# A change to a kernel

A Trainium2 kernel in Tile for eight cores. Each change is traced through the code before it is run; then its result is given, and at the end why.

## The reference

~~~python
import jax, jax.numpy as jnp
from jax import lax
import numpy as np
D_MODEL = 2048
BATCH = 1
SEQ = 256
DEPTH = 2
EPS = 1e-6
N_EVEN = (DEPTH + 1) // 2
N_ODD = DEPTH // 2
D_CONV = D_MODEL // 2
D_POOL = D_MODEL - D_CONV
CONV_WIDTH = 31
POOL_WINDOWS = (2, 4, 8, 16)
POOL_GROUPS = len(POOL_WINDOWS)
POOL_GROUP_DIM = D_POOL // POOL_GROUPS
D_IN = 2 * D_CONV + D_POOL
FOURIER_GROUPS = 8
FOURIER_GROUP_DIM = D_MODEL // FOURIER_GROUPS
D_FF = 4 * D_MODEL
PLE_DIM = 256
kernel_name = "hybrid_conv_pool_fourier_encoder"
def rms_norm(x, g):
    x32 = x.astype(jnp.float32)
    y = x32 * lax.rsqrt(jnp.mean(x32 * x32, axis=-1, keepdims=True) + EPS)
    return (y * g.astype(jnp.float32)).astype(x.dtype)
def layer_norm(x, g, b):
    x32 = x.astype(jnp.float32)
    mu = jnp.mean(x32, axis=-1, keepdims=True)
    xc = x32 - mu
    y = xc * lax.rsqrt(jnp.mean(xc * xc, axis=-1, keepdims=True) + EPS)
    return (y * g.astype(jnp.float32) + b.astype(jnp.float32)).astype(x.dtype)
def conformer_conv(u, conv_w, conv_b, ln_g, ln_b):
    a, gate = jnp.split(u, 2, axis=-1)
    v = a * jax.nn.sigmoid(gate)
    half = CONV_WIDTH // 2
    v = lax.conv_general_dilated(
        v, conv_w[:, None, :], window_strides=(1,), padding=[(half, half)],
        dimension_numbers=("NWC", "WIO", "NWC"), feature_group_count=D_CONV) + conv_b
    return jax.nn.silu(layer_norm(v, ln_g, ln_b))
def multiscale_pool(u, pool_w, pool_scale):
    b, s, _ = u.shape
    ug = u.reshape(b, s, POOL_GROUPS, POOL_GROUP_DIM)
    ug32 = ug.astype(jnp.float32)
    cs = jnp.concatenate([jnp.zeros((b, 1, POOL_GROUPS, POOL_GROUP_DIM), jnp.float32),
                          jnp.cumsum(ug32, axis=1)], axis=1)
    t = np.arange(s)
    means = []
    for gi, win in enumerate(POOL_WINDOWS):
        lo = np.clip(t - win // 2, 0, s - 1)
        hi = np.clip(t + win // 2 - 1, 0, s - 1) + 1
        cnt = (hi - lo).astype(np.float32)[None, :, None]
        csg = cs[:, :, gi]
        means.append((csg[:, hi] - csg[:, lo]) / cnt)
    mixed = (jnp.stack(means, axis=2) - ug32).astype(u.dtype)
    y = jnp.einsum("bsgc,gcd->bsgd", mixed, pool_w).reshape(b, s, D_POOL)
    return y * pool_scale
def fourier_mix(h):
    b, s, d = h.shape
    hg = h.reshape(b, s, FOURIER_GROUPS, FOURIER_GROUP_DIM).astype(jnp.float32)
    f = jnp.fft.fftn(hg, axes=(1, 3), norm="ortho").real
    return f.reshape(b, s, d).astype(h.dtype)
def setup_float32(seed: int = 0) -> dict:
    key = jax.random.key(0)
    ks = iter(jax.random.split(key, 32))
    def w(shape, fan_in):
        return jax.random.normal(next(ks), shape, jnp.float32) * (fan_in ** -0.5)
    def gain(shape):
        return 1.0 + 0.1 * jax.random.normal(next(ks), shape, jnp.float32)
    def small(shape):
        return 0.02 * jax.random.normal(next(ks), shape, jnp.float32)
    return {
        "x": jax.random.normal(next(ks), (BATCH, SEQ, D_MODEL), jnp.float32),
        "p": jax.random.normal(next(ks), (DEPTH, BATCH, SEQ, PLE_DIM), jnp.float32),
        "ev_norm": gain((N_EVEN, D_MODEL)),
        "ev_w_in": w((N_EVEN, D_MODEL, D_IN), D_MODEL),
        "ev_conv_w": w((N_EVEN, CONV_WIDTH, D_CONV), CONV_WIDTH),
        "ev_conv_b": small((N_EVEN, D_CONV)),
        "ev_ln_g": gain((N_EVEN, D_CONV)),
        "ev_ln_b": small((N_EVEN, D_CONV)),
        "ev_pool_w": w((N_EVEN, POOL_GROUPS, POOL_GROUP_DIM, POOL_GROUP_DIM), POOL_GROUP_DIM),
        "ev_pool_scale": gain((N_EVEN, D_POOL)),
        "ev_w_out": w((N_EVEN, D_CONV + D_POOL, D_MODEL), D_CONV + D_POOL),
        "od_norm": gain((N_ODD, D_MODEL)),
        "od_w_out": w((N_ODD, D_MODEL, D_MODEL), D_MODEL),
        "mlp_norm": gain((DEPTH, D_MODEL)),
        "mlp_w1": w((DEPTH, D_MODEL, D_FF), D_MODEL),
        "mlp_w2": w((DEPTH, D_FF, D_MODEL), D_FF),
        "ple_norm": gain((DEPTH, D_MODEL)),
        "ple_w_gate": w((DEPTH, D_MODEL, D_MODEL), D_MODEL),
        "ple_w_proj": w((DEPTH, PLE_DIM, D_MODEL), PLE_DIM),
        "final_norm": gain((D_MODEL,)),
    }
def reference_float32(x, p, ev_norm, ev_w_in, ev_conv_w, ev_conv_b, ev_ln_g, ev_ln_b,
              ev_pool_w, ev_pool_scale, ev_w_out, od_norm, od_w_out,
              mlp_norm, mlp_w1, mlp_w2, ple_norm, ple_w_gate, ple_w_proj, final_norm):
    for i in range(DEPTH):
        j = i // 2
        if i % 2 == 0:
            h = rms_norm(x, ev_norm[j])
            u = h @ ev_w_in[j]
            y_conv = conformer_conv(u[..., :2 * D_CONV], ev_conv_w[j], ev_conv_b[j],
                                    ev_ln_g[j], ev_ln_b[j])
            y_pool = multiscale_pool(u[..., 2 * D_CONV:], ev_pool_w[j], ev_pool_scale[j])
            x = x + jnp.concatenate([y_conv, y_pool], axis=-1) @ ev_w_out[j]
        else:
            h = rms_norm(x, od_norm[j])
            x = x + fourier_mix(h) @ od_w_out[j]
        h = rms_norm(x, mlp_norm[i])
        x = x + jnp.square(jax.nn.relu(h @ mlp_w1[i])) @ mlp_w2[i]
        g = jax.nn.sigmoid(rms_norm(x, ple_norm[i]) @ ple_w_gate[i])
        x = x + g * (p[i] @ ple_w_proj[i])
    return rms_norm(x, final_norm)
_drawn_inputs = setup_float32
def setup_float32(seed=0):
    import zlib
    import numpy as np
    out = dict(_drawn_inputs(seed))
    spreads = {}
    factors = {'ev_conv_b': 4.056, 'ev_ln_b': 7.707, 'ple_norm': 3.903}
    for name, (base, spread) in spreads.items():
        noise = np.random.default_rng([zlib.crc32(name.encode()), seed]).standard_normal(out[name].shape)
        drawn = base * np.exp(spread * noise) if base else spread * noise
        out[name] = __import__('jax').numpy.asarray(drawn.astype(out[name].dtype))
    for name, factor in factors.items():
        out[name] = (out[name] * factor).astype(out[name].dtype)
    return out
def setup_inputs():
    return {k: jnp.asarray(v).astype(jnp.bfloat16) for k, v in setup_float32(0).items()}
def reference(**inputs):
    out = reference_float32(**{k: v.astype(jnp.float32) for k, v in inputs.items()})
    return jax.tree.map(lambda v: v.astype(jnp.bfloat16), out)
~~~

## The kernel

This version passes the check below.

~~~python
import numpy as np
import concourse.bass as bass
from concourse.masks import make_identity
from concourse import mybir
A = mybir.AluOpType
F = mybir.ActivationFunctionType
X = mybir.AxisListType.X
BF = mybir.dt.bfloat16
F32 = mybir.dt.float32
ALL = ("core_a", "core_b", "hbm")
GROUPS = [list(range(8))]
EPS = 1e-6
WINDOWS = (2, 4, 8, 16)
RT = 2048 ** -0.5
def input_shard_spec():
    return {
        "x": (None, None, ALL),
        "ev_norm": (None, ALL),
        "ev_w_in": (None, ALL, None),
        "ev_conv_w": (None, None, ALL),
        "ev_conv_b": (None, ALL),
        "ev_ln_g": (None, ALL),
        "ev_ln_b": (None, ALL),
        "ev_w_out": (None, None, ALL),
        "od_norm": (None, ALL),
        "od_w_out": (None, None, ALL),
        "mlp_norm": (None, ALL),
        "mlp_w1": (None, None, ALL),
        "mlp_w2": (None, ALL, None),
        "ple_norm": (None, ALL),
        "ple_w_gate": (None, None, ALL),
        "ple_w_proj": (None, None, ALL),
        "final_norm": (ALL,),
    }
def _bands():
    t = np.arange(256)
    out = np.zeros((8, 128, 2, 2, 256), np.float32)
    for c in range(8):
        win = WINDOWS[c // 2]
        lo = np.clip(t - win // 2, 0, 255)
        hi = np.clip(t + win // 2 - 1, 0, 255) + 1
        b = ((t[:, None] >= lo[None, :]) & (t[:, None] < hi[None, :])).astype(np.float32)
        b = b / (hi - lo)[None, :].astype(np.float32) - np.eye(256, dtype=np.float32)
        out[c, :, :, 0, :] = b.reshape(2, 128, 256).transpose(1, 0, 2)
    return out
def _bf16(a):
    import ml_dtypes
    return a.astype(ml_dtypes.bfloat16)
def kernel(tc, ins, outs):
    nc = tc.nc
    out = outs[0]
    pid = nc.sync.partition_id()
    V, S, P, T = nc.vector, nc.scalar, nc.gpsimd, nc.tensor
    band = _bands()
    hi = _bf16(band[:, :, :, 0, :])
    lo = _bf16(band[:, :, :, 0, :] - hi.astype(np.float32))
    band_d = nc.inline_tensor(np.ascontiguousarray(np.stack([hi, lo], axis=3)), name="band")
    n = np.arange(256)
    ang = 2 * np.pi * np.outer(n, n) / 256
    cs, sn = np.cos(ang) / 16, np.sin(ang) / 16
    dft_np = np.concatenate([cs, sn], axis=1).reshape(2, 128, 512).transpose(1, 0, 2)
    dft_d = nc.inline_tensor(_bf16(np.ascontiguousarray(dft_np)), name="dft")
    import contextlib
    with contextlib.ExitStack() as stack:
        pool = lambda nm, **k: stack.enter_context(tc.sbuf_pool(name=nm, bufs=1, **k))
        cst = pool("cst")
        wts = pool("wts")
        com = pool("com")
        tmp = stack.enter_context(tc.sbuf_pool(name="tmp", bufs=6))
        pacc = stack.enter_context(tc.psum_pool(name="pacc", bufs=1))
        psm = stack.enter_context(tc.psum_pool(name="psm", bufs=1))
        pwm = stack.enter_context(tc.psum_pool(name="pwm", bufs=1))
        import itertools
        turn_acc, turn_sm = itertools.cycle(range(4)), itertools.cycle(range(3))
        def acc(shape, nm="acc", dt=F32):
            return pacc.tile(shape, dt, name=nm, tag=f"acc{next(turn_acc)}")
        def sm(shape, nm="sm", dt=F32):
            return psm.tile(shape, dt, name=nm, tag=f"sm{next(turn_sm)}")
        early_cm = tc.sbuf_pool(name="early", bufs=1)
        early = early_cm.__enter__()
        stack.enter_context(tc.manual_schedule(engines={mybir.EngineType.PE, mybir.EngineType.Pool, mybir.EngineType.SP, mybir.EngineType.DVE, mybir.EngineType.Activation}))
        chain = []
        held = []
        depth = [3]
        def ld(dst, src, free=False):
            i = nc.sync.dma_start(out=dst, in_=src)
            while held:
                tc.add_manual_dep(i.ins, held.pop().ins.name, mybir.DependencyInfo(mybir.DependencyClass.Sync, mybir.DependencyReason.DATA), reason="load after an exchange")
            if len(chain) >= depth[0] and not free:
                tc.add_manual_dep(i.ins, chain[-depth[0]].ins.name, mybir.DependencyInfo(mybir.DependencyClass.Sync, mybir.DependencyReason.DATA), reason="few loads in flight")
            chain.append(i)
            return i
        idb = cst.tile([128, 128], BF, name="idb")
        xt = early.tile([128, 2, 256], BF, name="xt")
        nc.sync.dma_start(out=xt[:], in_=ins["x"][0].rearrange("(t p) n -> p t n", p=128))
        rowC = early.tile([31, 128], BF, name="rowC")
        rowA = early.tile([2, 128], BF, name="rowA")
        kp = lambda ap: ap.rearrange("(k p) -> k p", p=128)
        nc.scalar.dma_start(out=rowA[:], in_=kp(ins["ev_norm"][0]))
        nc.scalar.dma_start(out=rowC[0:31], in_=ins["ev_conv_w"][0])
        win = early.tile([128, 2, 3072], BF, name="win")
        rows = early.tile([21, 128], BF, name="rows")
        LNG, LNB, ODN, MLN, PLN, PSC, CVB = 0, 1, 2, 4, 8, 12, 20
        rowsrc = [(rows[LNG:LNG + 1], ins["ev_ln_g"][:, :]), (rows[LNB:LNB + 1], ins["ev_ln_b"][:, :]),
                  (rows[ODN:ODN + 2], kp(ins["od_norm"][0])), (rows[MLN:MLN + 4], kp(ins["mlp_norm"][:, :].flatten())),
                  (rows[PLN:PLN + 4], kp(ins["ple_norm"][:, :].flatten())), (rows[PSC:PSC + 8], kp(ins["ev_pool_scale"][0])), (rows[CVB:CVB + 1], ins["ev_conv_b"][:, :])]
        for q in (4, 5, 2, 3, 0, 1):
            ld(win[:, :, q * 512:(q + 1) * 512], ins["ev_w_in"][0, :, q * 512:(q + 1) * 512].rearrange("(k p) n -> p k n", p=128), free=True)
        bnd = early.tile([128, 2, 2, 256], BF, name="bnd")
        ld(bnd[:], band_d[bass.ds(pid, 1)].rearrange("o p k h n -> p (o k) h n"), free=True)
        for dst, src in rowsrc:
            nc.sync.dma_start(out=dst, in_=src)
        RX = [com.tile([128, 2, 8, 128], BF, name=f"RX{t}") for t in range(2)]
        RR = [com.tile([128, 2, 8, 128], BF, name=f"RR{t}") for t in range(2)]
        RY = [com.tile([128, 2, 8, 128], BF, name=f"RY{t}") for t in range(2)]
        RS0 = com.tile([128, 9, 2], F32, name="RS0")
        RLN = [com.tile([128, 9, 2], F32, name=f"RLN{t}") for t in range(2)]
        def small(nm):
            return [com.tile([128, 9, 1], F32, name=f"{nm}{t}") for t in range(2)]
        RSS, RS2, RS3, RS4 = [com.tile([128, 9, 2], F32, name=f"RSA{i}") for i in range(2)], [small("RSB"), small("RSB1")], small("RSC"), small("RSD")
        flat = lambda ts: [x[:] for x in ts]
        wide = lambda tl: tl[:].rearrange("p a r n -> p (a r n)").rearrange("p (r f) -> p r f", r=8)
        shared = flat(RX + RR + RY + [RS0] + RLN + RSS + RS2[0] + RS2[1] + RS3 + RS4)
        cc = stack.enter_context(tc.collective(replica_groups=GROUPS, shared_outs=shared, sems=56))
        sems = iter(cc.sems)
        def bc(dst, src):
            sem = next(sems)
            cc.remote_dma_broadcast_einops(dst, src, remote_sem=sem, repeat="R p f -> S p R f")
            cc.wait_inc(sem, 16, acquire=[dst])
        pair = []
        def bc2(dst, src):
            pair.append((dst, next(sems) if not pair else pair[0][1]))
            cc.remote_dma_broadcast_einops(dst, src, remote_sem=pair[0][1], repeat="R p f -> S p R f")
            if len(pair) == 2:
                cc.wait_inc(pair[0][1], 32, acquire=[d for d, _ in pair])
                pair.clear()
        def a2a(dst, src):
            sem = next(sems)
            cc.remote_dma_broadcast_einops(dst, src, remote_sem=sem, rearrange="R p S f -> S p R f")
            cc.wait_inc(sem, 16, acquire=[dst])
        wz = cst.tile([128, 512], BF, name="wz")
        V.memset(wz[:], 0.0)
        make_identity(nc, idb[:])
        mhalf = cst.tile([128, 2], F32, name="mhalf")
        V.memset(mhalf[:], -0.5)
        warm = cst.tile([128, 1], F32, name="warm")
        S.activation(warm[:], mhalf[:, 0:1], F.Sigmoid)
        oneb = cst.tile([128, 256], BF, name="oneb")
        V.memset(oneb[:], 1.0)
        vp = early.tile([128, 286], BF, name="vp")
        V.memset(vp[:], 0.0)
        for x in [RS0] + RSS + RS2[0] + RS2[1] + RS3 + RS4:
            V.memset(x[:, 8], EPS)
        for x in RLN:
            V.memset(x[:, 8, 0:1], 0.0)
            V.memset(x[:, 8, 1:2], EPS)
        pw = pwm.tile([128, 512], F32, name="pw")
        def keep(n):
            for _ in range(n):
                T.matmul(pw[:], wz[:, 0:128], wz[:], start=True, stop=True)
        keep(4)
        idf = cst.tile([128, 128], F32, name="idf")
        vecC = early.tile([128, 33], F32, name="vecC")
        vec = cst.tile([128, 21], F32, name="vec")
        def col(i):
            return vec[:, i:i + 1]
        def rsqrt(dst, src):
            P.tensor_tensor(dst, src, mhalf[:, 0:src.shape[1]], A.pow)
        def diag_pair(v):
            hi = tmp.tile([128, 128], BF, name="dgh", tag="dgh")
            lo = tmp.tile([128, 128], BF, name="dgl", tag="dgl")
            V.tensor_scalar(hi[:], idb[:], v, None, A.mult)
            V.scalar_tensor_tensor(lo[:], idf[:], v, hi[:], A.mult, A.subtract)
            return hi, lo
        def spread_mm(ps, pair):
            for j in range(2):
                T.matmul(ps, oneb[:, 0:128], pair[j][:], start=(j == 0), stop=(j == 1))
        def spread(v, nm, pl=cst):
            pair = diag_pair(v)
            def rest():
                ps = sm([128, 128], "sp")
                spread_mm(ps[:], pair)
                o = pl.tile([128, 128], F32, name=nm)
                V.tensor_copy(o[:], ps[:])
                return o
            return rest
        xr = cst.tile([128, 2, 2, 128], F32, name="xr")
        pva = sm([128, 2], "pva", BF)
        T.transpose(pva[:], rowA[:], idb[0:2, 0:2])
        V.tensor_copy(vecC[:, 31:33], pva[:])
        px = [acc([128, 256], "px", BF) for k in range(2)]
        for k in range(2):
            for t in range(2):
                T.transpose(px[k][:, t * 128:(t + 1) * 128], xt[:, t, k * 128:(k + 1) * 128], idb[:])
        keep(1)
        hT = early.tile([128, 2, 256], BF, name="hT")
        S.mul(hT[:, 0], px[0][:], vecC[:, 31:32])
        V.tensor_scalar(hT[:, 1], px[1][:], vecC[:, 32:33], None, A.mult)
        xTb = early.tile([128, 2, 256], BF, name="xTb")
        for k in range(2):
            V.tensor_copy(xTb[:, k], px[k][:])
        ss0 = com.tile([128, 2], F32, name="ss0")
        sqj = early.tile([128, 2, 256], BF, name="sqj")
        for t in range(2):
            S.activation(sqj[:, t], xt[:, t], F.Square, scale=RT, accum_out=ss0[:, t:t + 1])
        bc(RS0[:, 0:8], ss0[:])
        id32 = early.tile([128, 32], BF, name="id32")
        diag = early.tile([128, 32, 32], BF, name="diag")
        def diags(e, b, n):
            e.tensor_tensor(diag[:, b:b + n], id32[:].unsqueeze(1).broadcast_to([128, n, 32]), vecC[:, b:b + n].unsqueeze(2).broadcast_to([128, n, 32]), A.mult)
        def part_T(j, nm, mid=None):
            snd = early.tile([128, 8, 256], BF, name=nm)
            for b in range(0, 8, 2):
                ps = acc([128, 2, 256], "pin")
                for i in range(2):
                    for k in range(2):
                        c0 = j * 1024 + (b + i) * 128
                        T.matmul(ps[:, i], win[:, k, c0:c0 + 128], hT[:, k], start=(k == 0), stop=(k == 1))
                last = (S.copy if b % 4 else V.tensor_copy)(snd[:, b:b + 2], ps[:])
                if mid and b == 2:
                    mid()
            return snd, last
        def gather(src, nm):
            ps = acc([128, 256], nm)
            first = None
            for r in range(8):
                i = T.matmul(ps[:], idb[:], src[:, r], start=(r == 0), stop=(r == 7))
                first = first or i
            return ps, first
        RA, RG, RP, RM = wide(RX[0]), wide(RX[1]), wide(RY[0]), wide(RY[1])
        RC = [RR[0][:, t] for t in range(2)]
        plw = early.tile([128, 8, 256], BF, name="plw")
        wout = wts.tile([128, 16, 256], BF, name="wout", tag="wo")
        w1_0 = wts.tile([128, 4, 16, 256], BF, name="w1_0", tag="bigA")
        def load_wout(h, n=4):
            ld(wout[:, n * h:n * h + n], ins["ev_w_out"][0, n * h * 128:(h + 1) * n * 128].rearrange("(k p) n -> p k n", p=128))
        def load_w1(i, w, q0, q1):
            for q in range(q0, q1):
                m, k0 = q // 4, q % 4 * 4
                ld(w[:, m, k0:k0 + 4], ins["mlp_w1"][i, k0 * 128:(k0 + 4) * 128, m * 256:m * 256 + 256].rearrange("(k p) n -> p k n", p=128))
        mx = early.tile([128, 256], BF, name="mx")
        spp = early.tile([128, 8, 2, 128], BF, name="spp")
        for h in range(2):
            for t in range(2):
                ps = acc([128, 4, 128], "pip")
                for k in range(2):
                    T.matmul(ps[:].rearrange("p s n -> p (s n)"), hT[:, k, t * 128:(t + 1) * 128], win[:, k, 2048 + h * 512:2048 + h * 512 + 512], start=(k == 0), stop=(k == 1))
                if h == 0 and t == 0:
                    pv0 = sm([128, 31], "pv0", BF)
                    T.transpose(pv0[:], rowC[:], idb[0:31, 0:31])
                    V.tensor_copy(vecC[:, 0:31], pv0[:])
                (S.copy if t else V.tensor_copy)(spp[:, 4 * h:4 * h + 4, t, :], ps[:])
                if h == 0 and t == 0:
                    V.tensor_reduce(id32[:], idb[:].rearrange("p (g c) -> p c g", g=4), X, A.max)
                    diags(V, 0, 8)
                    diags(P, 8, 4)
        a2a(RP, spp[:].rearrange("p s t n -> p s (t n)"))
        s0 = tmp.tile([128, 2], F32, name="s0", tag="s")
        V.tensor_reduce(s0[:], RS0[:].rearrange("p r f -> p f r"), X, A.add)
        r0 = cst.tile([128, 2], F32, name="r0")
        rsqrt(r0[:], s0[:])
        V.tensor_copy(idf[:], idb[:])
        sgt, last = part_T(1, "sgt")
        a2a(RG, sgt[:])
        diags(P, 24, 7)
        diags(P, 12, 4)
        pairs = [diag_pair(r0[:, 0:1])]
        sa, last = part_T(0, "sa", lambda: pairs.append(diag_pair(r0[:, 1:2])))
        a2a(RA, sa[:])
        held.append(last)
        for h in range(2):
            ld(plw[:, 4 * h:4 * h + 4], ins["ev_pool_w"][0, 2 * h:2 * h + 2].rearrange("g (k p) n -> p (g k) n", p=128))
        r0b = early.tile([128, 256], F32, name="r0b")
        pr0 = sm([128, 256], "pr0")
        for t in range(2):
            spread_mm(pr0[:, t * 128:(t + 1) * 128], pairs[t])
        S.copy(r0b[:], pr0[:])
        diags(V, 16, 8)
        pu, _ = gather(RP, "pu")
        ub = early.tile([128, 2, 128], BF, name="ub")
        for t in range(2):
            V.tensor_scalar(ub[:, t], pu[:, t * 128:(t + 1) * 128], r0[:, t:t + 1], None, A.mult)
        pg, _ = gather(RG, "pg")
        gg = early.tile([128, 256], F32, name="gg")
        sg = early.tile([128, 256], F32, name="sg")
        V.tensor_tensor(gg[:], pg[:], r0b[:], A.mult)
        S.activation(sg[:], gg[:], F.Sigmoid)
        pv = sm([128, 21], "pv", BF)
        T.transpose(pv[:], rows[:], idb[0:21, 0:21])
        V.tensor_copy(vec[:], pv[:])
        V.tensor_scalar(diag[:, 31], id32[:], col(CVB), None, A.mult)
        V.tensor_tensor(sg[:], sg[:], r0b[:], A.mult)
        pm = acc([128, 256], "pm")
        for tt in range(2):
            for h in range(2):
                T.matmul(pm[:], ub[:, tt], bnd[:, tt, h], start=(tt == 0 and h == 0), stop=(tt == 1 and h == 1))
        held.append(S.copy(mx[:], pm[:]))
        load_wout(2)
        load_wout(3)
        bc(RM, mx[:])
        pa, _ = gather(RA, "pa")
        for b, e in ((0, 144), (144, 256)):
            V.tensor_tensor(vp[:, 15 + b:15 + e], pa[:, b:e], sg[:, b:e], A.mult)
        lst = com.tile([128, 4], F32, name="lst")
        vc = early.tile([128, 2, 128], F32, name="vc")
        cps = [acc([128, 256], "pcv") for g in range(4)]
        for j in range(32):
            for g in range(4):
                s, c = slice(32 * g, 32 * g + 32), 32 * ((g + j) % 4)
                T.matmul(cps[g][c:c + 32], diag[s, j], vp[s, j:j + 256] if j < 31 else oneb[s], start=j < 4, stop=j >= 28)
        cs = early.tile([128, 4, 256], BF, name="cs")
        for t in range(2):
            for g in range(4):
                (S.copy if g < 2 else V.tensor_copy)(cs[:, g, t * 128:(t + 1) * 128], cps[g][:, t * 128:(t + 1) * 128])
        def conv(t):
            pc = sm([128, 128], "pc")
            for g in range(4):
                T.matmul(pc[:, 32 * g:32 * g + 32], cs[:, g, t * 128:(t + 1) * 128], id32[:], start=True, stop=True)
            S.activation(vc[:, t], pc[:], F.Copy, accum_out=lst[:, 2 * t:2 * t + 1])
            vs = tmp.tile([128, 128], F32, name="vs", tag="m")
            return S.activation(vs[:], pc[:], F.Square, scale=1.0 / 32, accum_out=lst[:, 2 * t + 1:2 * t + 2])
        ln = [{} for t in range(2)]
        def ln_stats(t):
            d = ln[t]
            tot = tmp.tile([128, 2], F32, name="tot", tag="s")
            V.tensor_reduce(tot[:], RLN[t][:].rearrange("p r f -> p f r"), X, A.add)
            mu2 = tmp.tile([128, 1], F32, name="mu2", tag="s")
            V.scalar_tensor_tensor(mu2[:], tot[:, 0:1], -1.0 / 1024 ** 2, tot[:, 0:1], A.mult, A.mult)
            var = tmp.tile([128, 1], F32, name="var", tag="s")
            V.tensor_scalar(var[:], mu2[:], tot[:, 1:2], EPS, A.add, A.max)
            d["var"] = var
            d["mu"] = com.tile([128, 1], F32, name=f"lmu{t}")
            V.tensor_scalar(d["mu"][:], tot[:, 0:1], 1.0 / 1024, None, A.mult)
        def ln_rs(t):
            d = ln[t]
            d["rs"] = com.tile([128, 1], F32, name=f"lrs{t}")
            rsqrt(d["rs"][:], d["var"][:])
        def ln_zn(t):
            zn = ln[t]["zn"] = tmp.tile([128, 128], F32, name="zn", tag="m")
            V.tensor_scalar(zn[:], vc[:, t], ln[t]["mu"][:], ln[t]["rs"][:], A.subtract, A.mult)
        def ln_a(t):
            pz = sm([128, 128], "pz")
            T.transpose(pz[:], ln[t]["zn"][:], idf[:])
            za = ln[t]["za"] = tmp.tile([128, 128], F32, name="za", tag="m")
            V.tensor_scalar(za[:], pz[:], col(LNG), col(LNB), A.mult, A.add)
            zs = ln[t]["zs"] = tmp.tile([128, 128], F32, name="zs", tag="m")
            S.activation(zs[:], za[:], F.Sigmoid)
        def ln_b(t):
            i = V.tensor_tensor(yc[:, t], ln[t]["za"][:], ln[t]["zs"][:], A.mult)
            bc(RC[t], yc[:, t])
            return i
        yp = early.tile([128, 8, 256], BF, name="yp")
        yc = early.tile([128, 2, 128], BF, name="yc")
        def mix(g, e, ms=(0, 1)):
            for m in ms:
                ps = acc([128, 256], "pyp")
                for k in range(2):
                    T.matmul(ps[:], plw[:, 2 * g + k, m * 128:(m + 1) * 128], RM[:, 2 * g + k], start=(k == 0), stop=(k == 1))
                if e[m] is S:
                    S.mul(yp[:, 2 * g + m], ps[:], col(PSC + 2 * g + m))
                else:
                    V.tensor_scalar(yp[:, 2 * g + m], ps[:], col(PSC + 2 * g + m), None, A.mult)
        xgA = com.tile([128, 2, 2, 128], F32, name="xgA", tag="xga")
        def xg_A(t):
            for a in range(2):
                V.tensor_scalar(xgA[:, t, a], xr[:, t, a], col(MLN + a), None, A.mult)
        ptm = cst.tile([128, 2, 2, 256], BF, name="ptm")
        prw = wts.tile([128, 2, 2, 256], BF, name="prw")
        dft = cst.tile([128, 2, 512], BF, name="dft")
        gfin = cst.tile([128, 256], BF, name="gfin")
        last_copy = [None]
        def sumsq(xtile, nm):
            sq = tmp.tile([128, 2, 128], BF, name="sq", tag="q")
            S.activation(sq[:], xtile, F.Square)
            return lambda: colsum(sq, nm)
        def colsum(sq, nm):
            ps = sm([128, 1], "pss")
            for a in range(2):
                T.matmul(ps[:], sq[:, a], oneb[:, 0:1], start=(a == 0), stop=(a == 1))
            o = com.tile([128, 1], F32, name=nm)
            last_copy[0] = V.tensor_scalar(o[:], ps[:], 1.0 / 2048, None, A.mult)
            return o
        def mean_sq(rcv):
            s = tmp.tile([128, 1], F32, name="mss", tag="s")
            V.tensor_reduce(s[:], rcv[:].rearrange("p r f -> p f r"), X, A.add)
            return s
        def norm_row(rcv, nm):
            m_ = mean_sq(rcv)
            r_ = com.tile([128, 1], F32, name=nm)
            rsqrt(r_[:], m_[:])
            return r_
        def proj_add(t, wtile, rhs_of, ks, xgs, g):
            ps = [acc([128, 128], "po") for a in range(2)]
            for kk in ks:
                for a in range(2):
                    for k in kk:
                        T.matmul(ps[a][:], wtile[:, k, a * 128:(a + 1) * 128], rhs_of(t, k), start=(k == ks[0][0]), stop=(k == ks[-1][-1]))
                    if kk is ks[-1]:
                        snd = com.tile([128, 128], BF, name=f"snd{t}{a}", tag=f"snd{t}{a}")
                        last = V.scalar_tensor_tensor(snd[:], ps[a][:], col(g + a), xgs[:, t, a], A.mult, A.add)
                        bc(RX[t][:, a], snd[:])
                        V.tensor_tensor(xr[:, t, a], xr[:, t, a], ps[a][:], A.add)
                yield None if kk is not ks[-1] else last
        def mlp(i, w1, lay, pj, g, order, parts, steps, hook, prep, finish):
            h1 = com.tile([128, 2, 8, 128], BF, name="h1", tag="h1")
            xga = com.tile([128, 2, 2, 128], F32, name="xga", tag="xga")
            sq, r2, r2b = [], [], []
            for step, (m2, t) in enumerate(order):
                ps = [acc([128, 128], "ph") for m in range(2)]
                ks = [[2 * r + a for r in range(8)] for a in range(2)] if m2 == 0 else [range(4 * c, 4 * c + 4) for c in range(4)]
                for kk in ks:
                    for m in range(2):
                        for k in kk:
                            T.matmul(ps[m][:], w1[:, m2, k, m * 128:m * 128 + 128], RX[t][:, k % 2, k // 2], start=(k == 0), stop=(k == 15))
                for m in range(2):
                    rl = tmp.tile([128, 128], F32, name="rl", tag="m")
                    S.activation(rl[:], ps[m][:], F.Relu)
                    V.scalar_tensor_tensor(h1[:, t, 2 * m2 + m], ps[m][:], 0.0, rl[:], A.max, A.mult)
                steps(step)
                if step == 0:
                    for t in range(2):
                        sq.append(tmp.tile([128, 2, 128], BF, name="sq", tag="q"))
                        S.activation(sq[t][:], xr[:, t], F.Square)
                elif step == 1:
                    ps = sm([128, 2], "pss")
                    for t in range(2):
                        for a in range(2):
                            T.matmul(ps[:, t:t + 1], sq[t][:, a], oneb[:, 0:1], start=(a == 0), stop=(a == 1))
                    o = com.tile([128, 2], F32, name=f"so{i}")
                    V.tensor_scalar(o[:], ps[:], 1.0 / 2048, None, A.mult)
                    bc(RSS[i][:, 0:8], o[:])
                elif step == 3:
                    m_ = tmp.tile([128, 2], F32, name="mss", tag="s")
                    V.tensor_reduce(m_[:], RSS[i][:].rearrange("p r f -> p f r"), X, A.add)
                    rc = tmp.tile([128, 2], F32, name="r2", tag="s")
                    V.reciprocal(rc[:], m_[:])
                    r2 = [spread(rc[:, t:t + 1], f"r2b{i}{t}") for t in range(2)]
                elif step == 4:
                    r2b = [f() for f in r2]
                elif step == 5:
                    for t in range(2):
                        for a in range(2):
                            S.mul(xga[:, t, a], xr[:, t, a], col(g + a))
            rsnd = [[com.tile([128, 8, 128], BF, name=f"rsnd{t}{a}", tag=f"rsnd{t}{a}") for a in range(2)] for t in range(2)]
            def w2_mm(ps, at, t, a, d):
                for k in range(8):
                    T.matmul(ps[:, at], lay["w2"][:, d, k, a * 128:a * 128 + 128], h1[:, t, k], start=(k == 0), stop=(k == 7))
            def w2_part(t, a, d0, mid=None):
                ps = acc([128, 4, 128], "py")
                for d in range(4):
                    if d == 2 and mid:
                        mid()
                    w2_mm(ps, d, t, a, d0 + d)
                if (t, a) == LAST:
                    return scaled(ps[:], d0, d0 + 4)
                return (S.copy if d0 else V.tensor_copy)(rsnd[t][a][:, d0:d0 + 4], ps[:])
            LAST = (1, 1)
            def scaled(ps, d0, d1):
                t, a = LAST
                return V.tensor_tensor(rsnd[t][a][:, d0:d1], ps, r2b[t][:].unsqueeze(1).broadcast_to([128, d1 - d0, 128]), A.mult)
            def w2_send(t, a):
                a2a(RR[t][:, a], rsnd[t][a][:])
            def take(t, a, eng=T):
                return taken(t, a, total(t, a, eng))
            def total(t, a, eng):
                if eng is T:
                    pr = sm([128, 128], "pr")
                    for r in range(8):
                        T.matmul(pr[:], idb[:], RR[t][:, a, r], start=(r == 0), stop=(r == 7))
                else:
                    pr = tmp.tile([128, 128], F32, name="prv", tag="m")
                    V.tensor_reduce(pr[:], RR[t][:, a].rearrange("p r n -> p n r"), X, A.add)
                return pr
            def taken(t, a, pr):
                dl = pr
                if (t, a) != LAST:
                    dl = tmp.tile([128, 128], F32, name="dl", tag="m")
                    V.tensor_tensor(dl[:], pr[:], r2b[t][:], A.mult)
                xs = com.tile([128, 128], BF, name=f"xs{t}{a}", tag=f"xs{t}{a}")
                V.scalar_tensor_tensor(xs[:], dl[:], col(g + a), xga[:, t, a], A.mult, A.add)
                bc(RY[t][:, a], xs[:])
                return lambda: V.tensor_tensor(xr[:, t, a], xr[:, t, a], dl[:], A.add)
            def gate_mm(t, a, ps, mid=None, at=4):
                for r in range(8):
                    if r == at and mid:
                        mid()
                    T.matmul(ps[:], RY[t][:, a, r], lay["gw"][:, 2 * r + a], start=(a == 0 and r == 0), stop=(a == 1 and r == 7))
            def tokens_major(t):
                src, ident, dt = (xr, idf, F32) if i else (lay["xb"], idb, BF)
                px = sm([128, 2, 128], "pxt", dt)
                for a in range(2):
                    T.transpose(px[:, a], src[:, t, a], ident[:])
                return px
            rg = [None, None]
            def pre(t):
                rg[t] = norm_row(RS2[i][t], f"rg{i}{t}")
            def send_sums(t, s):
                o = s()
                bc(RS2[i][t][:, 0:8], o[:])
                return last_copy[0]
            gs = [None, None]
            def gate_sig(t, ps):
                gs[t] = tmp.tile([128, 256], F32, name="gz", tag="l")
                S.activation(gs[t][:], ps[:], F.Sigmoid, scale=rg[t][:])
            def gate_scale(t, ps):
                if gs[t] is None:
                    gate_sig(t, ps)
                V.tensor_tensor(gs[t][:], gs[t][:], pj[:, t], A.mult)
                return gs[t]
            s_, px = [None, None], [None, None]
            rest = []
            for e in parts:
                if len(e) == 2:
                    while rest:
                        rest.pop()()
                    rest.append(take(*e, V))
                else:
                    last = w2_part(*e)
                    if e[2]:
                        w2_send(*e[:2])
                        hook(e[:2], last)
            if i:
                rest.pop()()
                early10 = total(1, 0, V)
                w2_part(1, 1, 0)
                s_[0] = sumsq(xr[:, 0], f"sy{i}0")
            else:
                rest.pop()()
                early01 = total(0, 1, V)
            psa, psb = acc([128, 3, 128], "pya"), acc([128, 1, 128], "pyb")
            for d in range(3):
                if i and d == 1:
                    send_sums(0, s_[0])
                w2_mm(psa, d, 1, 1, 4 + d)
            scaled(psa[:], 4, 7)
            w2_mm(psb, 0, 1, 1, 7)
            scaled(psb[:], 7, 8)
            w2_send(1, 1)
            if not i:
                update = taken(0, 1, early01)
                pr10 = total(1, 0, T)
                update()
                s_[0] = sumsq(xr[:, 0], f"sy{i}0")
            prep(0)
            hook("xs10", taken(1, 0, early10 if i else pr10)())
            if i:
                pre(0)
            sq1 = tmp.tile([128, 2, 128], BF, name="sq", tag="q")
            S.activation(sq1[:, 0], xr[:, 1, 0], F.Square)
            pg_ = [acc([128, 256], "pgt") for t in range(2)]
            gate_mm(0, 0, pg_[0])
            if not i:
                send_sums(0, s_[0])
            if i:
                px[0] = tokens_major(0)
                gate_mm(0, 1, pg_[0], lambda: rest.append(take(1, 1)), 5)
            else:
                rest.append(take(1, 1))
                px[0] = tokens_major(0)
                gate_mm(0, 1, pg_[0])
            rest.pop()()
            if not i:
                pre(0)
            if i:
                gz = gate_scale(0, pg_[0])
            S.activation(sq1[:, 1], xr[:, 1, 1], F.Square)
            s_[1] = lambda: colsum(sq1, f"sy{i}1")
            prep(1)
            gate_mm(1, 0, pg_[1], lambda: hook("sums1", send_sums(1, s_[1])), 6 if i else 2)
            if not i:
                gz = gate_scale(0, pg_[0])
                pre(1)
            if i:
                finish(0, px[0], gz, lambda: pre(1))
                next(turn_sm)
                px[1] = tokens_major(1)
            gate_mm(1, 1, pg_[1])
            if not i:
                px[1] = tokens_major(1)
                finish(0, px[0], gz, lambda: gate_sig(1, pg_[1]))
            finish(1, px[1], gate_scale(1, pg_[1]))
        xz = com.tile([128, 2, 2, 128], BF, name="xz")
        pT = cst.tile([128, 2, 2, 256], BF, name="pT")
        pj = [cst.tile([128, 2, 256], F32, name=f"pj{i}") for i in range(2)]
        def y_of(t, k):
            return RC[t][:, k] if k < 8 else yp[:, k - 8, t * 128:(t + 1) * 128]
        poolk, convk = list(range(8, 16)), list(range(8))
        held.append(conv(0))
        bc(RLN[0][:, 0:8], lst[:, 0:2])
        load_wout(0)
        held.append(conv(1))
        load_wout(1)
        load_w1(0, w1_0, 0, 2)
        bc(RLN[1][:, 0:8], lst[:, 2:4])
        mix(0, (V, V))
        mix(1, (S, V))
        ln_stats(0)
        ln_rs(0)
        ln_stats(1)
        ln_rs(1)
        mix(2, (S, S))
        ln_zn(0)
        mix(3, (S, S))
        po_ = [proj_add(t, wout, y_of, [poolk[:4], poolk[4:], convk], xgA, MLN) for t in range(2)]
        next(po_[0])
        ln_a(0)
        ln_zn(1)
        ln_b(0)
        V.tensor_copy(xr[:].rearrange("p t a n -> p a t n"), xTb[:].rearrange("p a (t n) -> p a t n", t=2))
        next(po_[0])
        ln_a(1)
        held.append(ln_b(1))
        load_w1(0, w1_0, 2, 4)
        next(po_[1])
        next(po_[1])
        xg_A(0)
        held.append(next(po_[0]))
        load_w1(0, w1_0, 4, 5)
        xg_A(1)
        gw0 = wts.tile([128, 16, 256], BF, name="gw0")
        lay0, lay1 = {"gw": gw0}, {}
        def load_w2(i, w):
            for d in range(8):
                for h in range(2):
                    ld(w[:, d, 4 * h:4 * h + 4], ins["mlp_w2"][i, h * 512:(h + 1) * 512, d * 256:(d + 1) * 256].rearrange("(k p) n -> p k n", p=128))
        def load_gate(i, w):
            for j in range(4):
                ld(w[:, 4 * j:4 * j + 4], ins["ple_w_gate"][i, j * 512:(j + 1) * 512].rearrange("(k p) n -> p k n", p=128))
        def second_half():
            held.append(next(po_[1]))
            early_cm.__exit__(None, None, None)
            late = pool("late")
            lay0["w2"] = late.tile([128, 8, 8, 256], BF, name="w2_0")
            lay1["w1"] = late.tile([128, 4, 16, 256], BF, name="w1_1")
            lay1["gw"] = late.tile([128, 16, 256], BF, name="gw1")
            lay1["odw"] = wts.tile([128, 16, 256], BF, name="odw", tag="wo")
            depth[0] = 4
            load_w1(0, w1_0, 5, 12)
            ld(ptm[:], ins["p"][:, 0].rearrange("i (t p) n -> p i t n", p=128))
            ld(prw[:], ins["ple_w_proj"][:, :, :].rearrange("i (k p) n -> p i k n", p=128))
            load_w1(0, w1_0, 12, 16)
            load_w2(0, lay0["w2"])
            load_gate(0, gw0)
            ld(dft[:], dft_d[:, :, :])
            load_odw(0)
        def load_odw(h):
            ld(lay1["odw"][:, 4 * h:4 * h + 4], ins["od_w_out"][0, h * 512:(h + 1) * 512].rearrange("(k p) n -> p k n", p=128))
        def hook0(at, mark):
            if at == "xs10":
                return
            held.append(mark)
            if at == (0, 0):
                load_odw(1)
                for a in range(2):
                    V.tensor_scalar(dftg[:, a, 0:256], dft[:, a, 0:256], col(ODN + a), None, A.mult)
                    V.tensor_scalar(dftg[:, a, 256:], dft[:, a, 256:], col(ODN + a), -1.0, A.mult, A.mult)
            elif at == (0, 1):
                load_odw(2)
            elif at == "sums1":
                load_odw(3)
                load_w1(1, lay1["w1"], 0, 2)
                depth[0] = 3
        def ple_t(i):
            ps = sm([128, 2, 256], "ppt", BF)
            for k in range(2):
                for t in range(2):
                    T.transpose(ps[:, k, t * 128:(t + 1) * 128], ptm[:, i, t, k * 128:(k + 1) * 128], idb[:])
            S.copy(pT[:, i], ps[:])
        def ple_p(i):
            ps = sm([128, 2, 256], "ppj")
            for t in range(2):
                for k in range(2):
                    T.matmul(ps[:, t], pT[:, i, k, t * 128:(t + 1) * 128], prw[:, i, k], start=(k == 0), stop=(k == 1))
            S.copy(pj[i][:], ps[:])
        def steps0(step):
            if step == 5:
                ple_t(0)
            elif step == 6:
                ple_p(0)
        pd = [None, None]
        drt = [com.tile([128, 512], BF, name=f"drt{t}") for t in range(2)]
        rf = [None, None]
        zc = [[com.tile([128, 256], BF, name=f"zc{t}{h}") for h in range(2)] for t in range(2)]
        xrb = lay0["xb"] = com.tile([128, 2, 2, 128], BF, name="xrb")
        dftg = cst.tile([128, 2, 512], BF, name="dftg")
        def prep0(t):
            S.copy(xrb[:, t], xr[:, t])
        gz_, pt_ = [None, None], []
        def channels(t, lhs, first):
            if first:
                pd[t] = [acc([128, 256], "pdc"), acc([128, 256], "pds")]
            for a in range(2):
                for h in range(2):
                    T.matmul(pd[t][h][:], lhs[:, t, a], dftg[:, a, h * 256:(h + 1) * 256], start=(first and a == 0), stop=(not first and a == 1))
        def finish0(t, px, gz, before_sums=None):
            gz_[t] = gz
            x2 = tmp.tile([128, 256], F32, name="x2", tag="l")
            V.tensor_tensor(x2[:], px[:].rearrange("p a n -> p (a n)"), gz_[t][:], A.add)
            if before_sums:
                before_sums()
            if t == 1:
                pt = [back(0)]
                S.copy(xz[:, 0], pt[0][:])
                channels(0, xrb, True)
            fs = tmp.tile([128, 256], F32, name="fs", tag="l")
            o = com.tile([128, 1], F32, name=f"sz{t}")
            ii = S.activation(fs[:], x2[:], F.Square, scale=RT, accum_out=o[:])
            bc(RS3[t][:, 0:8], o[:])
            if t == 0:
                return
            held.append(ii)
            load_w1(1, lay1["w1"], 2, 4)
            pt.append(back(1))
            V.tensor_copy(xz[:, 1], pt[1][:])
            rf[0] = norm_row(RS3[0], "rf0")
            channels(0, xz, False)
            channels(1, xrb, True)
            channels(1, xz, False)
            pt_.extend(pt)
            for h in range(2):
                S.copy(zc[0][h][:], pd[0][h][:])
            rf[1] = norm_row(RS3[1], "rf1")
            V.tensor_scalar(drt[0][:], dft[:, 0], rf[0][:], None, A.mult)
            S.copy(zc[1][0][:], pd[1][0][:])
            V.tensor_copy(zc[1][1][:], pd[1][1][:])
            V.tensor_scalar(drt[1][:], dft[:, 1], rf[1][:], None, A.mult)
        def back(t):
            pt = sm([128, 2, 128], "pxg")
            for a in range(2):
                T.transpose(pt[:, a], gz_[t][:, a * 128:(a + 1) * 128], idf[:])
            return pt
        second_half()
        halves = [(s // 2, s % 2) for s in range(8)]
        mlp(0, w1_0, lay0, pj[0], PLN, halves, [(0, 0, 0), (0, 1, 0), (1, 0, 0), (1, 1, 0), (0, 0, 4), (0, 1, 4), (0, 0), (1, 0, 4)], steps0, hook0, prep0, finish0)
        w2_1 = lay1["w2"] = wts.tile([128, 8, 8, 256], BF, name="w2_1", tag="bigA")
        RF = RY
        xgB = com.tile([128, 2, 2, 128], F32, name="xgB", tag="xga")
        pf = [acc([128, 128], "pf") for s in range(2)]
        def tokens_dft(ps, t, a, tt):
            for h in range(2):
                T.matmul(ps[:], zc[tt][h][:, a * 128:a * 128 + 128], drt[tt][:, h * 256 + t * 128:h * 256 + t * 128 + 128],
                         start=(tt == 0 and h == 0), stop=(tt == 1 and h == 1))
        tokens_dft(pf[0], 0, 0, 0)
        ple_t(1)
        for t in range(2):
            for a in range(2):
                if t:
                    pf.append(acc([128, 128], "pf"))
                if t or a:
                    tokens_dft(pf[-1], t, a, 0)
                tokens_dft(pf[2 * t + a], t, a, 1)
                yf = com.tile([128, 128], BF, name=f"yf{t}{a}")
                mark = (S.copy if a else V.tensor_copy)(yf[:], pf[2 * t + a][:])
                (bc2 if t else bc)(RF[t][:, a], yf[:])
        for t in range(2):
            V.tensor_tensor(xr[:, t], xr[:, t], pt_[t][:], A.add)
        ple_p(1)
        for t in range(2):
            for a in range(2):
                V.tensor_scalar(xgB[:, t, a], xr[:, t, a], col(MLN + 2 + a), None, A.mult)
        def f_of(t, k):
            return RF[t][:, k % 2, k // 2]
        for t in range(2):
            if t:
                held.append(endB)
                load_w1(1, lay1["w1"], 4, 5)
            endB, = proj_add(t, lay1["odw"], f_of, [list(range(0, 16, 2)) + list(range(1, 16, 2))], xgB, MLN + 2)
        held.append(endB)
        depth[0] = 4
        load_w1(1, lay1["w1"], 5, 16)
        ld(gfin[:], ins["final_norm"][:].unsqueeze(0).broadcast_to([128, 256]))
        load_w2(1, w2_1)
        load_gate(1, lay1["gw"])
        fin = com.tile([128, 2, 256], F32, name="fin")
        fo = com.tile([128, 2, 256], BF, name="fo")
        ost_ = wts.tile([128, 16, 256], BF, name="ost", tag="wo")
        ost = [ost_[:, 8 * t:8 * t + 8] for t in range(2)]
        r6 = [None, None]
        def store(t, b, e, parts, rows=slice(0, 128)):
            for eng, c, d in parts:
                dst, src = ost[t][rows, c:d], wide(RX[t])[rows, c:d]
                if eng is V:
                    V.tensor_scalar(dst, src, r6[t][rows], None, A.mult)
                else:
                    S.mul(dst, src, r6[t][rows])
            nc.sync.dma_start(out=out[0, t * 128 + rows.start:t * 128 + rows.stop, b * 256:e * 256].rearrange("p (r f) -> p r f", r=e - b), in_=ost[t][rows, b:e])
        def finish1(t, px, gz, mid=None):
            if t:
                r6[0] = norm_row(RS4[0], "r60")
            V.tensor_tensor(fin[:, t], px[:].rearrange("p a n -> p (a n)"), gz[:], A.add)
            fs = tmp.tile([128, 256], F32, name="fs", tag="l")
            o = com.tile([128, 1], F32, name=f"sf{t}")
            S.activation(fs[:], fin[:, t], F.Square, scale=RT, accum_out=o[:])
            bc(RS4[t][:, 0:8], o[:])
            V.tensor_tensor(fo[:, t], fin[:, t], gfin[:], A.mult)
            if mid:
                mid()
            if t == 0:
                bc(wide(RX[0]), fo[:, 0])
                return
            for h in range(2):
                bc(wide(RX[1])[64 * h:64 * h + 64], fo[64 * h:64 * h + 64, 1])
            store(0, 0, 4, [(V, 0, 4)])
            store(0, 4, 8, [(S, 7, 8), (V, 4, 7)])
            r6[1] = norm_row(RS4[1], "r61")
            for h in range(2):
                store(1, 0, 8, [(S, 6, 8), (V, 0, 6)], slice(64 * h, 64 * h + 64))
        mlp(1, lay1["w1"], lay1, pj[1], PLN + 2, halves, [(0, 0, 0), (0, 1, 0), (1, 0, 0), (0, 0, 4), (0, 1, 4), (0, 0), (1, 0, 4), (0, 1)], lambda step: None, lambda at, mark: None, lambda t: None, finish1)
~~~

## The check

Each version is built for the chip and then run in the instruction-level simulator with its race detector on. The run must end, and the outputs must be finite and agree with the reference within bounds. A version can fail by a data race, a semaphore race, a deadlock, NaN or inf, wrong values, a read of memory that it has not written, or a refusal by the build. The simulator fills memory that was never written with NaN and refuses most reads of bytes that still belong to an earlier tile. Tile gives a tile its slot at its first write; tiles of one tag take their slots in the order in which the code first writes them, while other ready work may be reordered; a deadlock over slots is found when the kernel is built.

## Change 1, to the kernel above

~~~diff
--- before.py
+++ after.py
@@ -227,7 +227,7 @@
                 i = T.matmul(ps[:], idb[:], src[:, r], start=(r == 0), stop=(r == 7))
                 first = first or i
             return ps, first
-        RA, RG, RP, RM = wide(RX[0]), wide(RX[1]), wide(RY[0]), wide(RY[1])
+        RG, RP, RM = wide(RX[1]), wide(RY[0]), wide(RY[1])
         RC = [RR[0][:, t] for t in range(2)]
         plw = early.tile([128, 8, 256], BF, name="plw")
         wout = wts.tile([128, 16, 256], BF, name="wout", tag="wo")
@@ -266,7 +266,8 @@
         diags(P, 12, 4)
         pairs = [diag_pair(r0[:, 0:1])]
         sa, last = part_T(0, "sa", lambda: pairs.append(diag_pair(r0[:, 1:2])))
-        a2a(RA, sa[:])
+        for h in range(2):
+            a2a(RX[0][:, h], sa[:, :, h * 128:(h + 1) * 128])
         held.append(last)
         for h in range(2):
             ld(plw[:, 4 * h:4 * h + 4], ins["ev_pool_w"][0, 2 * h:2 * h + 2].rearrange("g (k p) n -> p (g k) n", p=128))
@@ -290,17 +291,20 @@
         V.tensor_copy(vec[:], pv[:])
         V.tensor_scalar(diag[:, 31], id32[:], col(CVB), None, A.mult)
         V.tensor_tensor(sg[:], sg[:], r0b[:], A.mult)
-        pm = acc([128, 256], "pm")
-        for tt in range(2):
-            for h in range(2):
-                T.matmul(pm[:], ub[:, tt], bnd[:, tt, h], start=(tt == 0 and h == 0), stop=(tt == 1 and h == 1))
-        held.append(S.copy(mx[:], pm[:]))
-        load_wout(2)
-        load_wout(3)
-        bc(RM, mx[:])
-        pa, _ = gather(RA, "pa")
-        for b, e in ((0, 144), (144, 256)):
-            V.tensor_tensor(vp[:, 15 + b:15 + e], pa[:, b:e], sg[:, b:e], A.mult)
+        for h in range(2):
+            pa = acc([128, 128], "pa")
+            for r in range(8):
+                T.matmul(pa[:], idb[:], RX[0][:, h, r], start=(r == 0), stop=(r == 7))
+            if h == 0:
+                pm = acc([128, 256], "pm")
+                for tt in range(2):
+                    for h in range(2):
+                        T.matmul(pm[:], ub[:, tt], bnd[:, tt, h], start=(tt == 0 and h == 0), stop=(tt == 1 and h == 1))
+                held.append(S.copy(mx[:], pm[:]))
+                load_wout(2)
+                load_wout(3)
+                bc(RM, mx[:])
+            V.tensor_tensor(vp[:, 15 + h * 128:143 + h * 128], pa[:], sg[:, h * 128:(h + 1) * 128], A.mult)
         lst = com.tile([128, 4], F32, name="lst")
         vc = early.tile([128, 2, 128], F32, name="vc")
         cps = [acc([128, 256], "pcv") for g in range(4)]
@@ -585,15 +589,16 @@
         def y_of(t, k):
             return RC[t][:, k] if k < 8 else yp[:, k - 8, t * 128:(t + 1) * 128]
         poolk, convk = list(range(8, 16)), list(range(8))
-        held.append(conv(0))
+        V.tensor_copy(xr[:].rearrange("p t a n -> p a t n"), xTb[:].rearrange("p a (t n) -> p a t n", t=2))
+        conv(0)
         bc(RLN[0][:, 0:8], lst[:, 0:2])
         load_wout(0)
         held.append(conv(1))
         load_wout(1)
-        load_w1(0, w1_0, 0, 2)
+        load_w1(0, w1_0, 0, 4)
         bc(RLN[1][:, 0:8], lst[:, 2:4])
         mix(0, (V, V))
-        mix(1, (S, V))
+        mix(1, (S, S))
         ln_stats(0)
         ln_rs(0)
         ln_stats(1)
@@ -606,11 +611,9 @@
         ln_a(0)
         ln_zn(1)
         ln_b(0)
-        V.tensor_copy(xr[:].rearrange("p t a n -> p a t n"), xTb[:].rearrange("p a (t n) -> p a t n", t=2))
         next(po_[0])
         ln_a(1)
-        held.append(ln_b(1))
-        load_w1(0, w1_0, 2, 4)
+        ln_b(1)
         next(po_[1])
         next(po_[1])
         xg_A(0)
~~~

### Trace

1. The diff, hunk by hunk.
 - Alias `RA` (the wide view of `RX[0]`) goes.
 - The single `a2a(RA, sa[:])` becomes two, into `RX[0][:, h]` from `sa[:, :, h * 128:(h + 1) * 128]`; one more semaphore.
 - The `pm` block moves inside a new `for h in range(2)` loop that gathers `pa` as `[128, 128]` per half. It takes one more `acc` turn, and `vp` is written per half.
 - The `xr` copy moves ahead of `conv(0)`, and `conv(0)` no longer enters `held`.
 - `load_w1(0, w1_0, 0, 2)` becomes `0, 4`, and `mix(1, (S, V))` becomes `(S, S)`.
 - The later `xr` copy, `held.append(ln_b(1))` and `load_w1(0, w1_0, 2, 4)` go.

2. Does anything still name `RA`? Its two uses were the `a2a` and `gather(RA, "pa")`; both are replaced. `gather` still serves `RP` and `RG`. Closed.

3. Are the split exchanges shaped correctly? `RX[0]` is `[128, 2, 8, 128]`, so `RX[0][:, h]` is `[128, 8, 128]`. The source slice of `sa` `[128, 8, 256]` is also `[128, 8, 128]`. Under `"R p S f -> S p R f"` the source's dim 1 is the destination core, and the receiver's dim 1 is the sender. This is the form that `w2_send` uses with `RR[t][:, a]`. Half h therefore holds tokens h*128 to h*128+127 from every sender, and the reader `RX[0][:, h, r]` sums r = 0..7 over that half. The two halves cover disjoint bytes.

4. Do the semaphores suffice? The before-count is: RS0, RP, RG, RA, RM, two RLN, two RC = 9; first `proj_add` pair 4, giving 13; `mlp(0)` 1+4+4+2 = 11, giving 24; RS3 2, giving 26; RF 2 plus one shared, giving 29; second `proj_add` pair 4, giving 33; `mlp(1)` 11, giving 44; RS4 2, RX[0] 1, RX[1] 2, giving 49. The change makes it 50 of `sems=56`. Each new exchange has its own semaphore, reaching 16 with a wait for 16, so no increment of one can meet the other's wait.

5. Can a peer overwrite `RX[0]` while a slow core still gathers from it? The next remote write there is `bc(RX[t][:, a], snd[:])` in `proj_add`. Its last matmuls read `RC[0]`, which needs every peer's `yc`. A peer's `yc` follows its convolution, and that reads `vp` after both `pa` products have been formed. So every core has finished both gathers before any `snd` can arrive. Closed by that data path.

6. PSUM tags. The cycle is four tags; call the tag of `pu` 0 and `pg` 1. New order: `pa` half 0 takes 2, `pm` takes 3, `pa` half 1 takes 0, and the four `pcv` take 1, 2, 3, 0. Tag 0 needs `pu` read, which the two `ub` writes do earlier on VectorE. Tag 2 for `pcv` needs `pa` half 0 consumed, and that multiplication precedes the conv matmuls. Tag 0 for the last `pcv` needs `pa` half 1 consumed, likewise earlier. Everything later shifts by one turn, preserving its distances. No slot cycle appears.

7. Can the moved TensorE work wait in a ring between cores? `pa` half 0 waits for all senders' first `sa` half, sent before this block. `pm`, then the `mx` broadcast, follow; neither `sa` send needs `RM`. No cycle.

8. Run the new loop by hand.
 Outer trip 1 begins with h = 0: eight matmuls sum `RX[0][:, 0, r]` into `pa`. The test `if h == 0` holds. Inside it stands:
 `for tt in range(2):`
 `for h in range(2):`
 These rebind the same Python name. At tt=0 the matmul uses h=0 with start, then h=1; at tt=1 it uses h=0, then h=1 with stop. `pm` itself is correct: `bnd[:, tt, h]` covers both high and low parts. The name h is left at 1.

9. What does the product of outer trip 1 then use? The line after the `if` is `V.tensor_tensor(vp[:, 15 + h * 128:143 + h * 128], pa[:], sg[:, h * 128:(h + 1) * 128], A.mult)`. With h = 1 it writes `vp[:, 143:271]` from `pa` of tokens 0..127 times `sg[:, 128:256]`. It does not write `vp[:, 15:143]`.
 Neither `load_wout(2)` nor `bc` restores the name, because their parameters and locals are separate.

10. Outer trip 2: the range iterator assigns h = 1. `pa` sums `RX[0][:, 1, r]`, the `if` is skipped, and the product again writes `vp[:, 143:271]`, now with the proper values. Both writes are on VectorE to the same tile and Tile orders them, so the last value stands and no race results.

11. What remains in `vp[:, 15:143]`? `V.memset(vp[:], 0.0)` wrote the full 286 columns, and no other line writes there. Reading it is therefore legal and finite: zeros. Conv reads `vp[s, j:j + 256]` for j = 0..30. For output token 0 the nonzero region starts at column 143, out of reach of j up to 30; the result is only the bias. Outputs 0..112 have bias only, and the next fifteen are missing most taps. Outputs 128..142 also lack left taps.

12. Does this become NaN or merely wrong? The layer norm gets bias-only rows. `var` has `EPS` as its floor, the pow is finite, and `zn` is finite. `y_conv` for nearly half the sequence bears no relation to the reference and goes through `wout` into the residual. The Fourier mix over the sequence axis then spreads the error to every token.

13. The remaining edits, briefly. The early `xr` copy reads `xTb`, written long before, and `xr` has no earlier reader. `load_w1(0, w1_0, 0, 4)` targets fresh `w1_0` columns; the removed `held` entries order load timing, while tile dependencies cover the data. `S.mul` from PSUM with `col(PSC + 3)` into bf16 SBUF is a legal ScalarE operation, the same form as `mix(2)`.

14. Weighing: exchange order, semaphores, tags and operands close. The rebinding of h is certain on every schedule, and leaves columns 15..142 of `vp` at zero. The forecast is a completed run with finite outputs far from the reference.

Verdict before the run: it gives wrong values (chance of passing: 2 in 100).

### Result

The version gave wrong values.

~~~text
AssertionError: relative error 3.107876e-01 > 2e-2
assert 0.31078757797612894 < 0.02
~~~

## Trying a fix

Steps 8 to 11 of the trace found it: the inner `for h in range(2):` around `bnd[:, tt, h]` rebinds the outer h, so columns 15 to 142 of `vp` stay zero. That explains the relative error 3.107876e-01 against 2e-2. A repair has to give the inner loop its own name.

~~~diff
--- before.py
+++ after.py
@@ -299,6 +299,6 @@
                 pm = acc([128, 256], "pm")
                 for tt in range(2):
-                    for h in range(2):
-                        T.matmul(pm[:], ub[:, tt], bnd[:, tt, h], start=(tt == 0 and h == 0), stop=(tt == 1 and h == 1))
+                    for b in range(2):
+                        T.matmul(pm[:], ub[:, tt], bnd[:, tt, b], start=(tt == 0 and b == 0), stop=(tt == 1 and b == 1))
                 held.append(S.copy(mx[:], pm[:]))
                 load_wout(2)
~~~

With the inner index named b, h stays 0 through the first outer trip, so `vp[:, 15:143]` receives tokens 0 to 127 and the second trip fills 143 to 270. The matmuls into `pm` are unchanged. The semaphore count stays at 50 of 56 and no tile is added. What remains is a fault that wrong values could have hidden; the completed run makes a race in the moved loads or the split exchange unlikely. Chance of passing: 88 in 100.

The patched version passed the check.

The run confirms that giving the inner loop its own name b cures the fault. It gives up nothing of the change: both exchanges into `RX[0]`, the early `xr` copy and `load_w1(0, w1_0, 0, 4)` stay. Renaming the outer loop's h, with its uses in the test `if h == 0` and the half slices, would do as well. The other hunks passed only together, and the patched version was not run on a chip.

## Why change 1 failed

The deciding rule is Python's scoping, seen in the code: an inner loop in the same function that uses the outer loop's name rebinds it. Before the change the `pm` block stood outside any loop over h, and every later use set h anew; the `vp` loop took its bounds from b and e. The emitted instructions carry the wrong slices, so a chip would compute wrong values too (not run).

The trace in hindsight. The forecast was right. Steps 8 and 9 decided it, by following h out of the `pm` block to the `vp` slice, and step 11 turned that into zeros. Recounted: the exchanges take 49 semaphores before and 50 after, of 56. With the tag of `pu` called 0, as in step 6, the `acc` turns from `pu` on are 0, 1, 2, 3, 0, then 1, 2, 3, 0 for `pcv`. Tokens 113 to 127 have 1 to 15 of 31 taps. The patched version keeps every other line of the change, so the closures of steps 3 to 7 and the load grouping of step 13 stand together under the simulator. The trace named no second fault, and the run showed none.

To carry over. When a block with its own loops is moved inside a new unrolled Python loop, list every loop name that it rebinds. Then evaluate the slices after the block with the values those names hold at its end.
